# A change to a kernel

A Trainium2 kernel in raw Bass. Each change is traced through the code before it is run; then its result is given, and at the end why.

## The inputs

From the reference program:

~~~python
D_MODEL = 1024
BATCH = 1
SEQ = 256
DEPTH = 1
DEC_BATCH = 8
DEC_SEQ = 16
PAST_LEN = 128
CHUNK = 64
Q_BLOCK = 128
N_MEM = 256
H_R = 4
DK_R = 64
DV_R = 128
ROPE_BASE = 10000.0
H_F = 8
D_F = 64
H_M = 4
D_M = 128
N_BRANCH = 3
N_GROUPS = 4
E_PER_GROUP = 8
D_EXPERT = 256
TOP_K = 2
EPS = 1e-6
RQK_W = H_R * DK_R
RV_W = H_R * DV_R
FOX_W = H_F * D_F
MEM_W = H_M * D_M
GATE_W = N_BRANCH * D_MODEL
SPLIT_SIZES = (RQK_W, RQK_W, RV_W, RV_W, FOX_W, FOX_W, FOX_W, H_F, MEM_W, GATE_W)
SPLIT_POINTS = tuple(sum(SPLIT_SIZES[:i + 1]) for i in range(len(SPLIT_SIZES) - 1))
N_IN = sum(SPLIT_SIZES)
kernel_name = 'hybrid_retention_fox_hmoe_stream_step'
F32 = jnp.float32
~~~

The reference program's inputs, by name, type and shape:

~~~text
x_prompt: float32 [1, 256, 1024]
x_sample: float32 [8, 16, 1024]
state_ret: float32 [1, 8, 4, 64, 128]
cache_fox_k: float32 [1, 8, 128, 8, 64]
cache_fox_v: float32 [1, 8, 128, 8, 64]
cache_fox_logf: float32 [1, 8, 128, 8]
cache_mem_k: float32 [1, 8, 256, 4, 128]
cache_mem_v: float32 [1, 8, 256, 4, 128]
mem_prompt: float32 [1, 256, 1024]
g_norm1: float32 [1, 1024]
w_in: float32 [1, 1024, 6664]
b_forget: float32 [1, 8]
g_fox_q: float32 [1, 64]
g_fox_k: float32 [1, 64]
g_mem_q: float32 [1, 128]
g_mem_in: float32 [1, 1024]
w_mem_kv: float32 [1, 1024, 1024]
g_mem_k: float32 [1, 128]
g_ret_out: float32 [1, 128]
w_br_ret: float32 [1, 512, 1024]
w_br_fox: float32 [1, 512, 1024]
w_br_mem: float32 [1, 512, 1024]
w_out: float32 [1, 1024, 1024]
g_norm2: float32 [1, 1024]
w_route_group: float32 [1, 1024, 4]
b_route_group: float32 [1, 4]
w_route_expert: float32 [1, 1024, 32]
b_route_expert: float32 [1, 32]
w_exp_gate: float32 [1, 4, 8, 1024, 256]
w_exp_up: float32 [1, 4, 8, 1024, 256]
w_exp_down: float32 [1, 4, 8, 256, 1024]
~~~

## The kernel

This version passes the check below. Parts that the changes do not touch are left out, as marked.

~~~python
from contextlib import ExitStack
import numpy as np
import concourse.bass as bass
from concourse import mybir
ALU = mybir.AluOpType
ACT = mybir.ActivationFunctionType
F32 = mybir.dt.float32
F32R = mybir.dt.float32r
AX = mybir.AxisListType.X
P = 128
D = 1024
KT = D // P
T = 3
TOK = T * P
SEQ, NB, NI, PAST, NMEM = 256, 8, 16, 128, 256
HR, HF, HM = 4, 8, 4
NG, NE, DE = 4, 8, 256
EPS = 1e-6
BIG = 1e30
GRAN = 2 * 512
CHUNKS = ([("mem", 8, 2)] * 2 + [("in", 8, 3)] * 7 + [("gate", 8, 3)] * 6 + [("br", 4, 3)] * 6 + [("out", 8, 3)] * 2)
C_MK, C_MV, C_RQK, C_RV, C_RG, C_FQ, C_FK, C_MQ, C_FV = range(9)
C_GATE, C_BR, C_OUT = 9, 15, 21
FIRST = [sum(c[1] // 2 for c in CHUNKS[:i]) for i in range(len(CHUNKS) + 1)]
NGRAN = FIRST[-1]
RAW_SLOTS, PART_SLOTS, PIECES = 4, 3, 18
CONST = {}
# ... lines 28 to 33 left out
N_CONST = _at
# ... lines 35 to 40 left out
CAP = P // 2
NR = NG * NE + NG
PAIRS = NG * NE // 2
QUADS = NG * NE // 4
GAIN = {}
# ... lines 46 to 49 left out
N_GAIN = _at
# ... lines 51 to 58 left out
    def granule(g):
        nonlocal split
        while split < min(g + 1 + ahead, NGRAN):
            s.append(("split", split))
            split += 1
        s.append(("k", g))
        s.extend(prep.get(g, []))
# ... lines 66 to 86 left out
    def gate(evacs=s):
        g = next(gates)
        granule(g)
        if g + 1 in FIRST:
            evacs.append(("evac", chunk_at[g]))
# ... lines 92 to 110 left out
    def opened(i):
        s.append(("unit_S", i))
    def turned(i, two):
        s.append(("unit_p", i))
    def values(i, two):
        s.extend(("unit_v", i + x) for x in range(1 + two))
    def pair(i, before, row):
        opened(i)
        if before is not None:
            turned(before, True)
        if row is not None:
            s.append(("unit_o", row))
        s.extend(("unit_s", i + x) for x in range(2))
        s.extend(("unit_w", i + x) for x in range(2))
        gate()
        if before is not None:
            values(before, True)
# ... lines 128 to 157 left out
    def merge(g):
        s.append(("merge", chunk_at[g]))
# ... lines 160 to 205 left out
def moe_schedule():
    s = []
    held = {}
    def plain(what, a, j=0):
        s.append((what, a, j, None, None))
    def step(what, a, j, bank):
        s.append((what, a, j, bank, held.get(bank)))
        held[bank] = (what, a, j)
    plain("pick_group", 0)
    plain("best", 0, 0)
    plain("info", 0)
    plain("best", 0, 1)
    step("compact", 0, 0, 0)
    step("compact", 0, 1, 1)
    s.append(("compact_low", 0, 0, 0, None))
    plain("slots", 0)
    plain("info", 1)
    plain("pick_half", 0, 0)
    s.append(("compact_low", 0, 1, 1, None))
    for j in range(2):
        step("gather_half", 0, j, 5 + j)
    plain("pick_half", 0, 1)
# ... lines 228 to 251 left out
        def ring_step(what, a, j):
            step(what, a, j, ring[0])
            ring.reverse()
# ... lines 255 to 290 left out
def program(nc, io):
    steps, units = schedule()
    moe = moe_schedule()
    NU = len(units)
    ctx = ExitStack()
    with ctx:
        base = (nc.sbuf_base + 31) // 32 * 32
        def at(name, shape, offset, dt=F32):
            return nc.alloc_sbuf_tensor_at(name, shape, dt, offset=base + offset)
        def sem(name):
            return ctx.enter_context(nc.semaphore(name))
        KB = 1024
# ... lines 303 to 319 left out
        def cst(name):
            a, n = CONST[name]
            return const[:, a:a + n]
        def gn(name):
            a, n = GAIN[name]
            return gain[:, a:a + n]
        used = [0]
        def sm(n):
            a = used[0]
            used[0] += n
            assert used[0] <= 560
            return small[:, a:a + n]
        ident = cst("ident")
        gk = sm(24)
# ... lines 334 to 343 left out
        ss2, rstd2, newton = sm(6), sm(3), sm(24)
# ... lines 345 to 348 left out
        x2 = at("x2", [P, T, D], o_h + 12 * KB)
# ... lines 350 to 356 left out
        h2T = at("h2T", [P, KT, TOK], o_z + 96 * KB)
# ... lines 358 to 374 left out
        NF_ROWS = P
# ... lines 376 to 408 left out
        sq_scratch = at("sq_scratch", [P, 512], o_z + 108 * KB)
# ... lines 410 to 414 left out
        NRT = 1344
        rt = at("rt", [P, NRT], o_ot + 12 * KB + 512)
        overflow = at("overflow", [1, 8], o_ot + 12 * KB + 512 + 4 * NRT, mybir.dt.int32)
        info_parts = at("info_parts", [P, T, 6, 2], o_ot + 12 * KB + 512 + 4 * NRT + 32, F32R)
# ... lines 419 to 439 left out
        def cst2(name):
            a, n = CONST2[name]
            return const2[:, a:a + n]
        x2_kept = nc.dram_tensor("x2_kept", [P, T, D], F32, kind="Internal").ap()
        ps = ctx.enter_context(nc.psum_tensor("banks", [P, 8, 512], F32))
# ... lines 445 to 456 left out
        gate_ready, br_mul, br_add, mt_ready, mt_hi, mt_evac, x2_ready, ss2_ready, rstd2_ready = (sem(n) for n in ("gate_ready", "br_mul", "br_add", "mt_ready", "mt_hi", "mt_evac", "x2_ready", "ss2_ready", "rstd2_ready"))
        x2t_lg_ready, x2t_even, x2t_odd, route_in, route_exp, taken_ready, rank_ready, info_in = (sem(n) for n in ("x2t_lg_ready", "x2t_even", "x2t_odd", "route_in", "route_exp", "taken_ready", "rank_ready", "info_in"))
# ... lines 459 to 475 left out
            def __init__(self, eng, s):
                self.eng, self.s, self.n = eng, s, 0
            def __call__(self, ins):
                self.n += 1
                ins.then_inc(self.s, 1)
                self.eng.wait_ge(self.s, self.n)
        I32 = mybir.dt.int32
        def piece_of(e, part):
            return 6 * (e // 2) + 2 * part + e % 2
        def second_in(c):
            return (mem_or_second_k if c % 6 // 2 == 1 else mem_or_second_v)[c % 2]
        def wait_second(pe, c):
            pe.wait_ge(second_in(c), 80)
        def wait_piece(pe, c):
            pe.wait_ge(piece_in[c % PIECES], 16 * (c // PIECES + 1 + (c >= PIECES and c % PIECES < 2)))
        def rsqrt(dve, chain, out, x, n):
            tmp = newton[:, 0:n]
            chain(dve.tensor_scalar(tmp.bitcast(I32), x.bitcast(I32), 1, None, ALU.logical_shift_right))
            chain(dve.tensor_scalar(out.bitcast(I32), tmp.bitcast(I32), -1.0, float(0x5F3759DF), ALU.mult, ALU.add))
            for step in range(3):
                chain(dve.tensor_tensor(tmp, out, out, ALU.mult))
                chain(dve.scalar_tensor_tensor(tmp, tmp, -0.5, x, ALU.mult, ALU.mult))
                ins = dve.scalar_tensor_tensor(out, tmp, 1.5, out, ALU.add, ALU.mult)
                if step < 2:
                    chain(ins)
            return ins
        def bank_of(c, t):
            if c < C_GATE:
                return ((0, 1), (2, 3), (4, 5, 6), (7, 0, 1), (2, 3, 4), (5, 6, 7), (0, 1, 2), (3, 4, 5), (0, 1, 2))[c][t]
            if c < C_BR + 4:
                return t
            return 3 * ((c - C_BR + 1) % 2) + t
        def last_user(c, t):
            for b in range(c - 1, -1, -1):
                for u in range(CHUNKS[b][2]):
                    if bank_of(b, u) == bank_of(c, t):
                        return b, u
            return None
        def wait_bank(pe, c, t):
            if last_user(c, t) is None:
                return
            b, u = last_user(c, t)
            if b >= C_BR:
                pe.wait_ge(br_mul, 3 * (b - C_BR) + u + 1)
            elif u == CHUNKS[b][2] - 1:
                pe.wait_ge(acc_evac, b + 1)
            else:
                pe.wait_ge(tile_evac[u], b + 1 if u == 0 else b - 1)
        chunk_of = [c for c in range(len(CHUNKS)) for _ in range(FIRST[c], FIRST[c + 1])]
        Z_OF = {C_FQ: 0, C_FK: 1, C_RV: 2, C_RG: 3, C_RQK: 4, C_FV: 5, C_MQ: 6}
        GATE_SLOT = [0, 1, 6, 4, 2, 3]
        TURN_BANK = [6, 7, 6, 7, 6, 7, 3, 4]
        LOGITS = 5
        RET_O, RET_T = (6, 7, 5, 3), (4, 6, 7, 5)
        MERGED_BANK = (6, 7, 3, 4, 6, 7, 0, 1)
        turns = [(name, j) for name in ("rqk", "fq", "fk", "mq", "mk") for j in range(4)]
        GAMMA_N = [float((1.0 - 2.0 ** (-5.0 - h)) ** NI) for h in range(HR)]
        SINGLE = [u[0] != "foxp" or u[1] % 2 == 1 for u in units]
        ROWED = [u[0] in ("foxs", "mems") for u in units]
        LAST_FOX = max(j for j, u in enumerate(units) if u[0] == "foxs")
        def group_of(i):
            return sum(SINGLE[:i])
        def row_unit(i):
            return sum(ROWED[:i])
        def last_of(i):
            return SINGLE[i]
        NGROUP = group_of(NU - 1) + 1
        rqk, rv, rg, fq, fk, fv, mq = (z[:, Z_OF[c], :, :] for c in (C_RQK, C_RV, C_RG, C_FQ, C_FK, C_FV, C_MQ))
        POSTED = {C_MK: 1, C_RQK: 2, C_RG: 3, C_FQ: 4, C_FK: 5, C_MQ: 6}
        NORMS = {C_MK: (mk[:, :, :], 8, P, "mem_k", 0), C_FQ: (fq, 24, 64, "fox_q", 1), C_FK: (fk, 24, 64, "fox_k", 2), C_MQ: (mq, 12, P, "mem_q", 3)}
        last_norm = [C_MK, C_FQ, C_FK, C_MQ]
        def fox_slot(b):
            return (3, 2, 0, 1)[b % 4]
        def doubled(i):
            return units[i][0] in ("foxp", "memp")
        def keys(i):
            return P if units[i][0] == "foxp" and units[i][2] == 0 else 256
        def turn_wait(eng, j):
            eng.wait_ge(odd_turned if j % 2 else even_turned, j // 2 + 1)
        def turn_out(eng, copy, i):
            name, j = turns[i]
            eng.wait_ge(turn_ready, i + 1)
            dst = {"rqk": rqkT, "fq": fqT, "fk": fkT, "mq": mqT, "mk": mkT}[name]
            n = NMEM if name == "mk" else TOK
            scale = {"fq": 64 ** -0.5, "mq": P ** -0.5}.get(name, 1.0)
            copy(dst[:, j, :], ps[:, 3 + i % 5, 0:n], scale).then_inc(odd_turned if i % 2 else even_turned, 1)
        zq = at("zq", [P, T * 512], o_work + 16 * KB)
        scratch = at("scratch", [P, 2, D], o_work)
# ... lines 564 to 568 left out
        def R(n):
            a = rt_used[0]
            rt_used[0] += n
            return rt[:, a:a + n]
# ... lines 573 to 588 left out
        def v(a, n):
            return a.rearrange("p (t n) -> p t n", t=T) if n else a
        def wide(a, n):
            return a.unsqueeze(2).to_broadcast([P, T, n])
        def first_best(dve, chain, values, n, mx, tmp, tmp_mx, onehot, rev):
            chain(dve.tensor_reduce(mx, values, AX, ALU.max))
            chain(dve.tensor_tensor(v(tmp, n), values, wide(mx, n), ALU.is_equal))
            chain(dve.tensor_tensor(v(tmp, n), v(tmp, n), v(cst(rev), n), ALU.mult))
            chain(dve.tensor_reduce(tmp_mx, v(tmp, n), AX, ALU.max))
            chain(dve.tensor_tensor(v(onehot, n), v(tmp, n), wide(tmp_mx, n), ALU.is_equal))
        def route_group(dve, chain):
            dve.wait_ge(x2t_lg_ready, KT + 1)
            L = v(r_l, 36)
            for t in range(T):
                ins = dve.scalar_tensor_tensor(L[:, t, :], ps[:, LOGITS, 36 * t:36 * t + 36], rstd2[:, t:t + 1], gn("route"), ALU.mult, ALU.add)
            chain(ins)
            first_best(dve, chain, L[:, :, 0:4], 4, r_m4, r_t4, r_x4, r_oh, "rev4")
            taken = taken_b[:, :].rearrange("p (t n) -> p t n", t=T)
            dve.tensor_copy(taken[:, :, 32:36], v(r_oh, 4)).then_inc(taken_ready, 1)
            x4 = r_x[:, 0:96].rearrange("p (t e g) -> p t e g", t=T, e=NE)
            chain(dve.tensor_tensor(x4, L[:, :, 4:36].rearrange("p t (g e) -> p t e g", g=NG), v(r_oh, 4).unsqueeze(2).to_broadcast([P, T, NE, NG]), ALU.mult))
            dve.tensor_reduce(v(r_le, 8), x4, AX, ALU.add)
            dve.wait_ge(s_route_in, 32)
            dve.tensor_copy(info_parts[:, :, 4, 0], cst2("token_row"))
            chain(dve.tensor_copy(info_parts[:, :, 5, 0], rstd2))
            dve.tensor_tensor(info_parts[:, :, 5, 1], rstd2, info_parts[:, :, 5, 0].bitcast(F32), ALU.subtract).then_inc(info_in, 1)
            dve.wait_ge(rank_ready, 1)
            rank = ps[:, 6, T * NR:T * NR + 4 * T].rearrange("p (t n) -> p t n", t=T)
            pos, mine = v(r_t4, 4), v(r_d4, 4)
            dve.tensor_tensor(pos, rank, v(cst2("first_slot"), 36)[:, :, 32:36], ALU.add)
            chain(dve.scalar_tensor_tensor(mine, rank, float(P), v(r_oh, 4), ALU.is_lt, ALU.mult))
            chain(dve.tensor_tensor(pos, pos, mine, ALU.mult))
            chain(dve.tensor_reduce(r_slots.rearrange("p (t r) -> p t r", t=T)[:, :, 2], pos, AX, ALU.add))
        def route_best(dve, chain, j):
# ... lines 623 to 632 left out
            dve.tensor_tensor(v(r_d4, 4), v(r_l, 36)[:, :, 0:4], wide(r_m4, 4), ALU.subtract)
            dve.tensor_tensor(r_d2, r_m2, r_m1, ALU.subtract).then_inc(route_in, 1)
        def route_slots(dve, chain):
            dve.wait_ge(rank_ready, 2)
            rank = v(ps[:, 6, 0:T * NR], NR)[:, :, 0:32]
            pos = v(r_pos, NR)[:, :, 0:32]
            chain(dve.tensor_tensor(pos, rank, v(cst2("first_slot"), NR)[:, :, 0:32], ALU.add))
            chain(dve.scalar_tensor_tensor(pos, rank, float(CAP), pos, ALU.is_lt, ALU.mult))
            x3 = r_x[:, 0:64 * T].rearrange("p (t r e) -> p t r e", t=T, r=2)
            chain(dve.tensor_tensor(x3, r_member[:, :, 0:2, 0:32], pos.unsqueeze(2).to_broadcast([P, T, 2, 32]), ALU.mult))
            slots = r_slots.rearrange("p (t r) -> p t r", t=T)[:, :, 0:2]
            chain(dve.tensor_reduce(slots, x3, AX, ALU.add))
            dve.tensor_copy(info_parts[:, :, 0:2, 0], slots).then_inc(info_in, 1)
            dve.tensor_scalar(v(r_keep, NR)[:, :, 0:32], rank, float(CAP), None, ALU.is_lt)
        def route_weights(dve, chain):
# ... lines 648 to 656 left out
            chain(dve.tensor_copy(info_parts[:, :, 2:4, 0], w))
            dve.tensor_tensor(info_parts[:, :, 2:4, 1], w, info_parts[:, :, 2:4, 0].bitcast(F32), ALU.subtract).then_inc(info_in, 1)
            chain(dve.tensor_scalar(r_full[0:1, :], r_full[0:1, :], float(CAP), None, ALU.is_gt))
            dve.scalar_tensor_tensor(overflow[0:1, 0:1], r_full_g[0:1, :], float(P), r_full[0:1, :], ALU.is_gt, ALU.max).then_inc(overflow_ready, 1)
        def overflow_weights(dve, chain):
            over = r_over.rearrange("p (t n) -> p t n", t=T)
            lost = r_x[:, 0:T]
            chain(dve.tensor_scalar(over, r_keep.rearrange("p (t n) -> p t n", t=T)[:, :, 0:32], -1.0, 1.0, ALU.mult, ALU.add))
            chain(dve.tensor_scalar(lost, r_slots.rearrange("p (t r) -> p t r", t=T)[:, :, 2], 0.0, None, ALU.is_equal))
            chain(dve.tensor_tensor(over, over, lost.unsqueeze(2).to_broadcast([P, T, NG * NE]), ALU.max))
            for r, r_wr in enumerate((r_w1, r_w2)):
                m_e = r_member[:, :, r, 0:32]
                chain(dve.tensor_tensor(m_e, m_e, over, ALU.mult))
                chain(dve.tensor_tensor(m_e, m_e, r_wr.unsqueeze(2).to_broadcast([P, T, NG * NE]), ALU.mult))
            chain(dve.tensor_tensor(over, r_member[:, :, 0, 0:32], r_member[:, :, 1, 0:32], ALU.add))
        def xs_of(p, k):
            if p < 2:
                return (xs_odd if k // 4 else xs_even), 2 * p + k // 2 % 2 + 1
            return (xs_odd if k // 2 % 2 else xs_even), 2 * (p // 2) + 2 + k // 4 + 1
        def rows_of(g):
            return g + 1
        def group_of_info(i):
            return max(i - 2, 0)
        def rows_fetched(g):
            return (g + 1) // 2 if g % 2 else g // 2
        def if_overflow(eng):
            eng.wait_ge(overflow_ready, 1)
            return eng.If(eng.value_load(overflow[0:1, 0:1], min_val=0, max_val=1))
        @block.sync
        def _(sp):
            def load(dst, src, s):
                sp.dma_start(dst, src).then_inc(s, 16)
            def granule(g):
                old = g - RAW_SLOTS
                if old >= 0:
                    sp.wait_ge(lo_ready, old + 2)
                load(raw[:, g % RAW_SLOTS, :], io["wstream"][g], raw_in[g % RAW_SLOTS])
            def load_piece(c):
                pair, part, e = c // 6, c % 6 // 2, 2 * (c // 6) + c % 2
                if c >= PIECES:
                    old = c - PIECES
                    sp.wait_ge((gu_half, gu_ready, dn_ready)[old % 6 // 2], old // 6 + (1 if old % 6 // 2 else 2))
                load(piece[c % PIECES][:, :], io["wexp"][e, :, 2048 * part:2048 * part + 2048], piece_in[c % PIECES])
            def load_half(c, half):
                part, e, old = c % 6 // 2, 2 * (c // 6) + c % 2, c - PIECES
                sp.wait_ge((gu_half, gu_ready, dn_ready)[old % 6 // 2], old // 6 + (1 if old % 6 // 2 else 2))
                src = io["wexp"][e, :, 2048 * part:2048 * part + 2048]
                dst, s = piece[c % PIECES], second_in(c) if half else piece_in[c % PIECES]
                if part == 1:
                    load(dst[:, 1024 * half:1024 * half + 1024], src[:, 1024 * half:1024 * half + 1024], s)
                else:
                    cols = slice(512 * half, 512 * half + 512)
                    load(dst[:, :].rearrange("p (f d) -> p f d", f=2)[:, :, cols], src.rearrange("p (f d) -> p f d", f=2)[:, :, cols], s)
# ... lines 710 to 718 left out
            for kind, *arg in steps:
# ... lines 720 to 778 left out
                elif kind == "residual" and i == 1:
                    sp.wait_ge(x2_ready, 2 * T)
                    sp.dma_start(io["y"][:, :, 512:1024], x2[:, :, 512:1024]).then_inc(s_x2, 16)
                    sp.dma_start(x2_kept[:, :, 512:1024], x2[:, :, 512:1024]).then_inc(s_x2, 16)
                elif kind == "turn_merged" and i == 1:
                    sp.wait_ge(gran_used, FIRST[C_OUT])
                    load(wr[:, :, :], io["wr"], s_route_in)
                    load(const2[:, :], io["const2"], s_route_in)
            sp.wait_ge(gran_used, NGRAN)
            for c in range(12, 6 * PAIRS):
                if c == 15:
# ... lines 790 to 816 left out
                sp.wait_ge(ov_acc, 6 * NG * NE + 1)
                sp.dma_start(io["y"], ov_y[:, :, :]).then_inc(s_x2, 16)
                sp.wait_ge(s_x2, 128)
            with sp.Else():
                pass
            sp.wait_ge(s_y, 16 * NG + 16)
        @block.scalar
        def _(act):
            for kind, *arg in steps:
                i = arg[0] if arg else 0
                if kind == "prep_mem":
                    act.wait_ge(s_memT[min(i // 2, 1)], 16 if i >= 2 else 32)
                    act.activation(memT_hi[:, i, :], memT[:, i, :], ACT.Copy, scale=gk[:, 8 + i:9 + i]).then_inc(act_hi, 1)
                elif kind == "prep_x":
                    act.wait_ge(s_xT_ffw, 32)
                    act.activation(hT_hi[:, i, :], xT[:, i, :], ACT.Copy, scale=gk[:, i:i + 1]).then_inc(act_hi, 1)
                elif kind == "prep_ff":
                    act.wait_ge(s_xT_ffw, 32)
                    act.activation(ffw_hi, ffw.rearrange("p (k n) -> p k n", n=8), ACT.Copy).then_inc(act_hi, 1)
                elif kind == "norm1":
                    act.wait_ge(s_memT[1], 32)
                    for t in range(2):
                        act.activation(scratch[:, t, :], memtok[:, t, :], ACT.Square, accum_out=ss[:, 3 + t:4 + t]).then_inc(ss_ready, 1)
                    act.wait_ge(s_xtok_gain, 32)
                    for t in range(T):
                        act.wait_ge(ss_ready, 1 + t)
                        act.activation(scratch[:, t % 2, :], xtok[:, t, :], ACT.Square, accum_out=ss[:, t:t + 1]).then_inc(ss_ready, 1)
                elif kind == "split":
                    act.wait_ge(raw_in[i % RAW_SLOTS], 16 * (i // RAW_SLOTS + 1))
# ... lines 846 to 969 left out
                elif kind == "turn_merged":
                    for j in range(4 * i, 4 * i + 4):
                        act.wait_ge(mt_ready, j + 1)
                        act.activation(mT_hi[:, j, :], ps[:, MERGED_BANK[j], 0:TOK], ACT.Copy).then_inc(mt_hi, 1)
                elif kind == "squares2":
                    act.wait_ge(u_oe, NGROUP)
                    for t in range(T):
                        act.wait_ge(x2_ready, T * i + t + 1)
                        if 3 * i + t:
                            act.wait_ge(ss2_ready, 3 * i + t)
                        act.activation(sq_scratch[:, :], x2[:, t, 512 * i:512 * i + 512], ACT.Square, accum_out=ss2[:, 3 * i + t:3 * i + t + 1]).then_inc(ss2_ready, 1)
                elif kind == "turn_x2":
                    for j in range(4 * i + 1, 4 * i + 4, 2):
                        act.wait_ge(x2t_lg_ready, j + 1)
                        act.activation(h2T[:, j, :], ps[:, TURN_BANK[j], 0:TOK], ACT.Copy, scale=gk[:, 16 + j:17 + j]).then_inc(x2t_odd, 1)
                elif kind == "x_parts":
                    if i == 0:
                        act.activation(neg_ident[:, :], ident, ACT.Copy, scale=-1.0)
                        act.wait_ge(lo_ready, NGRAN)
                    act.wait_ge(x2_ready, T * i + T)
                    for t in range(T):
                        act.activation(x_hi[i][t][:, :], x2[:, t, 512 * i:512 * i + 512], ACT.Copy).then_inc(xhi_ready, 1)
                    if i == 1:
                        for t in range(T):
                            act.wait_ge(xlo_psum, t + 1)
                            act.activation(x_lo[i][t][:, :], ps[:, t, :], ACT.Copy).then_inc(xparts_ready, 1)
            for what, a, j, bank, _ in moe:
# ... lines 997 to 1000 left out
                elif what == "compact":
                    act.wait_ge(compact_done, j + 1)
                    act.wait_ge(info_out, 1)
                    act.activation(xg_hi[:, 512 * j:512 * j + 512], ps[:, bank, :], ACT.Copy, scale=r_mine[:, 5:6]).then_inc(xg_hi_ready, 1)
                elif what == "rows":
                    act.wait_ge(rows_ready, rows_of(a))
# ... lines 1007 to 1010 left out
                elif what == "split_rows":
# ... lines 1012 to 1014 left out
                    for n in range(2):
                        cols = slice(512 * n, 512 * n + 512)
                        act.activation(xg_hi[:, cols], xrow[a % 2][:, cols], ACT.Copy, scale=r_mine[:, 5:6]).then_inc(xg_hi_ready, 1)
                elif what == "gather" and j % 2 == 0:
                    act.wait_ge(gather_done, 4 * a + j + 1)
# ... lines 1020 to 1059 left out
        def _(dve):
            chain = Chain(dve, dve_step)
            for kind, *arg in steps:
# ... lines 1063 to 1191 left out
                elif kind == "parts":
                    dve.wait_ge(ot_hi, i + 1)
                    dve.tensor_tensor(oT_lo[:, i, :], oT[:, i, :], oT_hi[:, i, :].bitcast(F32), ALU.subtract).then_inc(ot_lo, 1)
                elif kind == "turn_merged":
                    for j in range(4 * i, 4 * i + 4):
                        dve.wait_ge(mt_hi, j + 1)
                        dve.tensor_tensor(mT_lo[:, j, :], ps[:, MERGED_BANK[j], 0:TOK], mT_hi[:, j, :].bitcast(F32), ALU.subtract).then_inc(mt_evac, 1)
                elif kind == "residual":
                    if i == 0:
# ... lines 1201 to 1203 left out
                    for t in range(T):
                        if t < 2:
                            dve.wait_ge(out_tile, 2 * i + t + 1)
                        else:
                            dve.wait_ge(gran_used, FIRST[C_OUT + i + 1])
                        dve.tensor_tensor(x2[:, t, 512 * i:512 * i + 512], ps[:, bank_of(C_OUT + i, t), :], x2[:, t, 512 * i:512 * i + 512], ALU.add).then_inc(x2_ready, 1)
                elif kind == "turn_x2":
                    for j in range(4 * i, 4 * i + 4, 2):
                        dve.wait_ge(x2t_lg_ready, j + 1)
                        dve.tensor_scalar(h2T[:, j, :], ps[:, TURN_BANK[j], 0:TOK], gk[:, 16 + j:17 + j], None, ALU.mult).then_inc(x2t_even, 1)
                elif kind == "norm2":
                    dve.wait_ge(ss2_ready, 2 * T)
                    chain(dve.tensor_tensor(ss2[:, 0:T], ss2[:, 0:T], ss2[:, T:2 * T], ALU.add))
                    chain(dve.tensor_scalar(ss2[:, 0:T], ss2[:, 0:T], 1.0 / D, EPS, ALU.mult, ALU.add))
                    rsqrt(dve, chain, rstd2, ss2[:, 0:T], T).then_inc(rstd2_ready, 1)
                    dve.wait_ge(rstd2_ready, 1)
                elif kind == "x_parts" and i == 0:
                    for t in range(T):
                        dve.wait_ge(xhi_ready, t + 1)
                        dve.tensor_tensor(x_lo[i][t][:, :], x2[:, t, 0:512], x_hi[i][t][:, :].bitcast(F32), ALU.subtract).then_inc(xparts_ready, 1)
                elif kind == "route":
                    route_group(dve, chain)
            for what, a, j, bank, _ in moe:
# ... lines 1227 to 1237 left out
                elif what == "compact_low":
                    dve.wait_ge(xg_hi_ready, j + 1)
                    cols = slice(512 * j, 512 * j + 512)
                    dve.scalar_tensor_tensor(xg_lo[:, cols], ps[:, bank, :], r_mine[:, 5:6], xg_hi[:, cols].bitcast(F32), ALU.mult, ALU.subtract).then_inc(xg_lo_ready, 1)
                elif what == "keep_rows":
                    for n in range(2):
# ... lines 1244 to 1345 left out
        def _(pool):
            chain = Chain(pool, pool_step)
            def store(dst, src, s):
                pool.dma_start(dst, src).then_inc(s, 16)
# ... lines 1350 to 1457 left out
                    pool.tensor_tensor(z[:, GATE_SLOT[c % 2], 0, :], z[:, GATE_SLOT[c % 2], 0, :], z[:, GATE_SLOT[c], 0, :], ALU.add).then_inc(br_add, 1)
                elif kind == "logits" and i == 0:
                    pool.wait_ge(s_route_in, 32)
                    pool.wait_ge(u_v, NU)
                    pool.tensor_copy(before_b[:, :], cst2("before"))
                    pool.tensor_copy(ones_b[:, :], cst("ones")).then_inc(qb_tables_ready, 1)
            y_rows = io["y"].rearrange("p t d -> (p t) d")
            y_halves = io["y"].rearrange("p t (n d) -> (p t n) d", n=2)
            for what, a, j, bank, _ in moe:
                if what == "pick_group" and a:
                    pool.wait_ge(compact_done, 2)
                    pool.wait_ge(info_done, a + 2)
                    member = r_slots.rearrange("p (t r) -> p t r", t=T)
# ... lines 1471 to 1484 left out
                elif what == "rows_in":
# ... lines 1486 to 1489 left out
                    pool.indirect_dma_start(xrow[a % 2][:, :], None, y_rows, bass.IndirectOffsetOnAxis(ap=r_rows[:, 2 * a:2 * a + 1], axis=0),
                                            bounds_check=TOK - 1, oob_is_err=False).then_inc(s_xrow[a % 2], 16)
                elif what == "rows_back":
                    if a + 1 < NG:
# ... lines 1494 to 1497 left out
                    for n in range(2) if a + 1 == NG else ():
                        pool.wait_ge(acc_done, 2 * a + 3 + n)
                        pool.indirect_dma_start(y_halves, bass.IndirectOffsetOnAxis(ap=r_halves[:, n:n + 1], axis=0), xrow[a % 2][:, 512 * n:512 * n + 512], None,
                                                bounds_check=2 * TOK - 1, oob_is_err=False).then_inc(s_y, 16)
                    if a + 1 < NG:
                        pool.indirect_dma_start(y_rows, bass.IndirectOffsetOnAxis(ap=r_rows[:, 2 * a + 1:2 * a + 2], axis=0), xrow[a % 2][:, :], None,
                                                bounds_check=TOK - 1, oob_is_err=False).then_inc(s_y, 16)
            pool.wait_ge(s_out, 16 * 4)
            pool.wait_ge(s_fk_out, 16)
        @block.tensor
        def _(pe):
            mm = nc.tensor.matmul
            def parts(out, xh, xl, wh, wl, start, stop):
                mm(out, xh, wh, start=start, stop=False, skip_group_check=True)
                mm(out, xh, wl, start=False, stop=False, skip_group_check=True)
                return mm(out, xl, wh, start=False, stop=stop, skip_group_check=True)
            def token_ranks(part, c0, n, out):
                kw = dict(skip_group_check=True)
                pe.wait_ge(taken_ready, part + 1)
                pe.wait_ge(qb_tables_ready, NB + NB // 2 + 1)
                for t in range(T):
                    for u in range(t + 1):
                        mm(ps[:, 6, out[t]:out[t] + n], before_b[:, :] if u == t else ones_b[:, :], taken_b[:, NR * u + c0:NR * u + c0 + n], start=u == 0, stop=u == t, **kw)
                for u in range(T):
                    ins = mm(ps[0:1, 7, c0:c0 + n], ones_b[:, 0:1], taken_b[:, NR * u + c0:NR * u + c0 + n], start=u == 0, stop=u == 2, **kw)
                ins.then_inc(rank_ready, 1)
            halved = {a[0] for k, *a in steps if k == "k2"}
            def second_low(t):
                pe.wait_ge(xhi_ready, T + t + 1)
                mm(ps[:, t, :], ident, x2[:, t, 512:1024], start=True, stop=False, skip_group_check=True)
                mm(ps[:, t, :], neg_ident[:, :], x_hi[1][t][:, :], start=False, stop=True, skip_group_check=True).then_inc(xlo_psum, 1)
            for kind, *arg in steps:
                i = arg[0] if arg else 0
                if kind in ("k", "k2"):
                    c = chunk_of[i]
                    what, kt, nt = CHUNKS[c]
# ... lines 1534 to 1537 left out
                    if c in (0, C_RQK):
                        pe.wait_ge(act_lo, (KT if c else 0) + 2 * (i - FIRST[c]) + 2)
                    if what == "br":
                        pe.wait_ge(ot_lo, 4 * ((c - C_BR) // 2) + 2 * (i - FIRST[c]) + 2)
                    if what == "out":
                        pe.wait_ge(mt_evac, max(4 * (c - C_OUT) + 4, 2 * (i - FIRST[c]) + 2))
                    for kk in ((0,) if kind == "k" else (1,)) if i in halved else range(2):
                        pe.wait_ge(lo_ready, 1 if i == 0 and kk == 0 else i + 2)
                        k = 2 * (i - FIRST[c]) + kk
                        first, last = k == 0, k == kt - 1
                        cols = slice(512 * kk, 512 * kk + 512)
                        for t in range(nt):
                            tok = slice(t * P, t * P + P)
                            acc = ps[:, bank_of(c, t), :]
                            if first:
                                wait_bank(pe, c, t)
                            xh, xl = {"mem": (memT_hi, memT_lo), "br": (oT_hi, oT_lo), "out": (mT_hi, mT_lo)}.get(what, (hT_hi, hT_lo))
                            j = 4 * ((c - C_BR) // 2) + k if what == "br" else k
# ... lines 1556 to 1762 left out
                elif kind == "turn_x2":
                    pe.wait_ge(mt_evac, 8)
                    if i == 0:
                        pe.wait_ge(x2_ready, T)
                        for j in range(4):
                            if j >= 2:
                                pe.wait_ge(x2t_odd if j % 2 else x2t_even, j // 2)
                            for t in range(T):
                                ins = nc.tensor.transpose(ps[:, TURN_BANK[j], t * P:(t + 1) * P], x2[:, t, j * P:(j + 1) * P], ident)
                            ins.then_inc(x2t_lg_ready, 1)
                    else:
                        pe.wait_ge(x2t_even, 2)
                        pe.wait_ge(x2t_odd, 2)
                        for t in range(T):
                            pe.wait_ge(x2_ready, T + t + 1)
                            for j in range(4, 8):
                                ins = nc.tensor.transpose(ps[:, TURN_BANK[j], t * P:(t + 1) * P], x2[:, t, j * P:(j + 1) * P], ident)
                                if t == T - 1:
                                    ins.then_inc(x2t_lg_ready, 1)
                elif kind == "logits":
                    pe.wait_ge(s_route_in, 32)
                    for k in range(4 * i, 4 * i + 4):
                        pe.wait_ge(x2t_odd if k % 2 else x2t_even, k // 2 + 1)
                        for t in range(T):
                            ins = mm(ps[:, LOGITS, 36 * t:36 * t + 36], h2T[:, k, t * P:(t + 1) * P], wr[:, k, :], start=k == 0 and t == 0, stop=k == KT - 1, skip_group_check=True)
                    if i:
                        ins.then_inc(x2t_lg_ready, 1)
                elif kind == "x_parts" and i == 1:
                    second_low(0)
                elif kind == "route":
                    token_ranks(0, 32, 4, [T * NR + 4 * t for t in range(T)])
                    second_low(1)
                    second_low(2)
            kw = dict(skip_group_check=True)
            def unread_passes(n):
                for _ in range(n):
                    mm(ps[:, 2, :], pick_g[:, 0, :], x_hi[0][0][:, :], start=True, stop=True, **kw)
            def bank_free(old):
                if old is None:
# ... lines 1802 to 1813 left out
            for what, a, j, b0, old in moe:
# ... lines 1815 to 1822 left out
                elif what == "info":
                    pe.wait_ge(info_in, min(a, 2) + 1)
                    pe.wait_ge(info_out, a)
                    pe.wait_ge(pick_group, group_of_info(a) + 1)
# ... lines 1827 to 1944 left out
def constants():
    a = np.zeros((P, N_CONST), np.float64)
    p = np.arange(P)
    def put(name, x):
        o, n = CONST[name]
        a[:, o:o + n] = x.reshape(P, n)
# ... lines 1951 to 1968 left out
    scale = 64 ** -0.5
# ... lines 1970 to 1979 left out
    put("rev4", np.tile(4.0 - np.arange(4), (P, T)))
    put("rev8", np.tile(8.0 - np.arange(8), (P, T)))
# ... lines 1982 to 1990 left out
    for name, x in (("before", (p[None, :] > p[:, None]).astype(float)), ("iota1", np.tile(np.arange(512) + 1, (P, 1))),
                    ("slot", P * np.arange(4)[None, :] + p[:, None] + 1), ("token_row", T * p[:, None] + np.arange(T)[None, :] + 1),
                    ("first_slot", np.tile(first, (P, T))), ("caps", np.tile(caps, (P, T)))):
# ... lines 1994 to 1997 left out
OUTS = [("y", (P, T, D)), ("fox_k", (P, T, 512)), ("fox_v", (P, T, 512)), ("logf", (P, T * 8)), ("mem_k", (P, 2, 512)), ("mem_v", (P, 2, 512)),
        ("state_s", (P, 4, HR, P)), ("state_p", (P, 2, P))]
def kernel(**inputs):
# ... lines 2001 to 2006 left out
    def by_token(a, t):
        return c(a.reshape(t, P, -1).transpose(1, 0, 2))
    def turned(a):
        return c(a.reshape(-1, KT, P).transpose(2, 1, 0))
    def granules(w):
        k, n = w.shape
        return w.reshape(k // 256, 2, P, n // 512, 512).transpose(3, 0, 2, 1, 4).reshape(-1, P, GRAN)
# ... lines 2014 to 2022 left out
    gk = np.concatenate([g[n].reshape(KT, P).T for n in ("g_norm1", "g_mem_in", "g_norm2")], axis=1)
# ... lines 2024 to 2031 left out
    arrays = {
        "xT": turned(x), "xtok": by_token(x, T), "memT": turned(mem), "memtok": by_token(mem, 2), "gk": c(gk), "gain": c(np.tile(gain, (P, 1))),
        "const": const, "const2": const2, "dtab": dtab, "qtab": qtab, "ffw": c(wff.reshape(KT, P, 8).transpose(1, 0, 2).reshape(P, 64)),
        "logc": c(np.tile(g["cache_fox_logf"][0].transpose(1, 0, 2).reshape(P, 64), (1, 2))), "wstream": c(np.concatenate(stream)),
# ... lines 2036 to 2041 left out
    io = {k: nc.dram_tensor(f"in_{k}", v.shape, mybir.dt.from_np(v.dtype), kind="ExternalInput").ap() for k, v in arrays.items()}
    io.update({k: nc.dram_tensor(f"out_{k}", s, F32, kind="ExternalOutput").ap() for k, s in OUTS})
# ... lines 2044 to 2046 left out
    def rows(a):
        return a.transpose(1, 0, 2).reshape(a.shape[0] * a.shape[1], -1)
# ... lines 2049 to 2057 left out
~~~

## The check

Each version is built for the chip and then run in the instruction-level simulator with its race detector on. The run must end, and the outputs must be finite and agree with the reference within bounds. A version can fail by a data race, a semaphore race, a deadlock, NaN or inf, wrong values, a read of memory that it has not written, or a refusal by the build. The simulator fills memory that was never written with NaN and refuses most reads of bytes that still belong to an earlier tile.

## Change 1, to the kernel above

~~~diff
--- before.py
+++ after.py
@@ -1,4 +1,5 @@
 from contextlib import ExitStack
+from itertools import product
 import numpy as np
 import concourse.bass as bass
 from concourse import mybir
@@ -217,8 +218,8 @@
     plain("best", 0, 1)
     step("compact", 0, 0, 0)
     step("compact", 0, 1, 1)
+    plain("slots", 0)
     s.append(("compact_low", 0, 0, 0, None))
-    plain("slots", 0)
     plain("info", 1)
     plain("pick_half", 0, 0)
     s.append(("compact_low", 0, 1, 1, None))
@@ -492,12 +493,13 @@
             tmp = newton[:, 0:n]
             chain(dve.tensor_scalar(tmp.bitcast(I32), x.bitcast(I32), 1, None, ALU.logical_shift_right))
             chain(dve.tensor_scalar(out.bitcast(I32), tmp.bitcast(I32), -1.0, float(0x5F3759DF), ALU.mult, ALU.add))
-            for step in range(3):
-                chain(dve.tensor_tensor(tmp, out, out, ALU.mult))
-                chain(dve.scalar_tensor_tensor(tmp, tmp, -0.5, x, ALU.mult, ALU.mult))
-                ins = dve.scalar_tensor_tensor(out, tmp, 1.5, out, ALU.add, ALU.mult)
-                if step < 2:
-                    chain(ins)
+            chain(dve.tensor_tensor(tmp, out, out, ALU.mult))
+            chain(dve.tensor_tensor(tmp, tmp, x, ALU.mult))
+            chain(dve.scalar_tensor_tensor(tmp, tmp, -10.0 / 3.0, tmp, ALU.add, ALU.mult))
+            chain(dve.scalar_tensor_tensor(out, tmp, 5.0, out, ALU.add, ALU.mult))
+            chain(dve.tensor_tensor(tmp, out, out, ALU.mult))
+            chain(dve.scalar_tensor_tensor(tmp, tmp, -0.5 * 0.375 ** 3, x, ALU.mult, ALU.mult))
+            ins = dve.scalar_tensor_tensor(out, tmp, 0.5625, out, ALU.add, ALU.mult)
             return ins
         def bank_of(c, t):
             if c < C_GATE:
@@ -597,7 +599,7 @@
             chain(dve.tensor_reduce(tmp_mx, v(tmp, n), AX, ALU.max))
             chain(dve.tensor_tensor(v(onehot, n), v(tmp, n), wide(tmp_mx, n), ALU.is_equal))
         def route_group(dve, chain):
-            dve.wait_ge(x2t_lg_ready, KT + 1)
+            dve.wait_ge(x2t_lg_ready, KT + 5)
             L = v(r_l, 36)
             for t in range(T):
                 ins = dve.scalar_tensor_tensor(L[:, t, :], ps[:, LOGITS, 36 * t:36 * t + 36], rstd2[:, t:t + 1], gn("route"), ALU.mult, ALU.add)
@@ -609,9 +611,6 @@
             chain(dve.tensor_tensor(x4, L[:, :, 4:36].rearrange("p t (g e) -> p t e g", g=NG), v(r_oh, 4).unsqueeze(2).to_broadcast([P, T, NE, NG]), ALU.mult))
             dve.tensor_reduce(v(r_le, 8), x4, AX, ALU.add)
             dve.wait_ge(s_route_in, 32)
-            dve.tensor_copy(info_parts[:, :, 4, 0], cst2("token_row"))
-            chain(dve.tensor_copy(info_parts[:, :, 5, 0], rstd2))
-            dve.tensor_tensor(info_parts[:, :, 5, 1], rstd2, info_parts[:, :, 5, 0].bitcast(F32), ALU.subtract).then_inc(info_in, 1)
             dve.wait_ge(rank_ready, 1)
             rank = ps[:, 6, T * NR:T * NR + 4 * T].rearrange("p (t n) -> p t n", t=T)
             pos, mine = v(r_t4, 4), v(r_d4, 4)
@@ -820,6 +819,13 @@
             with sp.Else():
                 pass
             sp.wait_ge(s_y, 16 * NG + 16)
+        def last_turned(j):
+            return ps[:, j % 2, P * (j // 2 - 2):P * (j // 2 - 1)]
+        def squares(act, i, t):
+            act.wait_ge(x2_ready, T * i + t + 1)
+            if 3 * i + t:
+                act.wait_ge(ss2_ready, 3 * i + t)
+            act.activation(sq_scratch[:, :], x2[:, t, 512 * i:512 * i + 512], ACT.Square, scale=D ** -0.5, accum_out=ss2[:, 3 * i + t:3 * i + t + 1]).then_inc(ss2_ready, 1)
         @block.scalar
         def _(act):
             for kind, *arg in steps:
@@ -973,15 +979,18 @@
                         act.activation(mT_hi[:, j, :], ps[:, MERGED_BANK[j], 0:TOK], ACT.Copy).then_inc(mt_hi, 1)
                 elif kind == "squares2":
                     act.wait_ge(u_oe, NGROUP)
-                    for t in range(T):
-                        act.wait_ge(x2_ready, T * i + t + 1)
-                        if 3 * i + t:
-                            act.wait_ge(ss2_ready, 3 * i + t)
-                        act.activation(sq_scratch[:, :], x2[:, t, 512 * i:512 * i + 512], ACT.Square, accum_out=ss2[:, 3 * i + t:3 * i + t + 1]).then_inc(ss2_ready, 1)
+                    for t in range(T - i):
+                        squares(act, i, t)
                 elif kind == "turn_x2":
+                    n = TOK - P * i
                     for j in range(4 * i + 1, 4 * i + 4, 2):
                         act.wait_ge(x2t_lg_ready, j + 1)
-                        act.activation(h2T[:, j, :], ps[:, TURN_BANK[j], 0:TOK], ACT.Copy, scale=gk[:, 16 + j:17 + j]).then_inc(x2t_odd, 1)
+                        act.activation(h2T[:, j, 0:n], ps[:, TURN_BANK[j], 0:n], ACT.Copy, scale=gk[:, 16 + j:17 + j]).then_inc(x2t_odd, 1)
+                    if i:
+                        squares(act, 1, T - 1)
+                        for j in (5, 7):
+                            act.wait_ge(x2t_lg_ready, KT + 4)
+                            act.activation(h2T[:, j, n:TOK], last_turned(j), ACT.Copy, scale=gk[:, 16 + j:17 + j]).then_inc(x2t_odd, 1)
                 elif kind == "x_parts":
                     if i == 0:
                         act.activation(neg_ident[:, :], ident, ACT.Copy, scale=-1.0)
@@ -1208,13 +1217,17 @@
                             dve.wait_ge(gran_used, FIRST[C_OUT + i + 1])
                         dve.tensor_tensor(x2[:, t, 512 * i:512 * i + 512], ps[:, bank_of(C_OUT + i, t), :], x2[:, t, 512 * i:512 * i + 512], ALU.add).then_inc(x2_ready, 1)
                 elif kind == "turn_x2":
+                    n = TOK - P * i
                     for j in range(4 * i, 4 * i + 4, 2):
                         dve.wait_ge(x2t_lg_ready, j + 1)
-                        dve.tensor_scalar(h2T[:, j, :], ps[:, TURN_BANK[j], 0:TOK], gk[:, 16 + j:17 + j], None, ALU.mult).then_inc(x2t_even, 1)
+                        dve.tensor_scalar(h2T[:, j, 0:n], ps[:, TURN_BANK[j], 0:n], gk[:, 16 + j:17 + j], None, ALU.mult).then_inc(x2t_even, 1)
+                    if i:
+                        for j in (4, 6):
+                            dve.wait_ge(x2t_lg_ready, KT + 3)
+                            dve.tensor_scalar(h2T[:, j, n:TOK], last_turned(j), gk[:, 16 + j:17 + j], None, ALU.mult).then_inc(x2t_even, 1)
                 elif kind == "norm2":
                     dve.wait_ge(ss2_ready, 2 * T)
-                    chain(dve.tensor_tensor(ss2[:, 0:T], ss2[:, 0:T], ss2[:, T:2 * T], ALU.add))
-                    chain(dve.tensor_scalar(ss2[:, 0:T], ss2[:, 0:T], 1.0 / D, EPS, ALU.mult, ALU.add))
+                    chain(dve.scalar_tensor_tensor(ss2[:, 0:T], ss2[:, 0:T], EPS, ss2[:, T:2 * T], ALU.add, ALU.add))
                     rsqrt(dve, chain, rstd2, ss2[:, 0:T], T).then_inc(rstd2_ready, 1)
                     dve.wait_ge(rstd2_ready, 1)
                 elif kind == "x_parts" and i == 0:
@@ -1461,6 +1474,11 @@
                     pool.wait_ge(u_v, NU)
                     pool.tensor_copy(before_b[:, :], cst2("before"))
                     pool.tensor_copy(ones_b[:, :], cst("ones")).then_inc(qb_tables_ready, 1)
+                elif kind == "route":
+                    pool.wait_ge(rstd2_ready, 1)
+                    pool.tensor_copy(info_parts[:, :, 4, 0], cst2("token_row"))
+                    chain(pool.tensor_copy(info_parts[:, :, 5, 0], rstd2))
+                    pool.tensor_tensor(info_parts[:, :, 5, 1], rstd2, info_parts[:, :, 5, 0].bitcast(F32), ALU.subtract).then_inc(info_in, 1)
             y_rows = io["y"].rearrange("p t d -> (p t) d")
             y_halves = io["y"].rearrange("p t (n d) -> (p t n) d", n=2)
             for what, a, j, bank, _ in moe:
@@ -1522,9 +1540,11 @@
                     ins = mm(ps[0:1, 7, c0:c0 + n], ones_b[:, 0:1], taken_b[:, NR * u + c0:NR * u + c0 + n], start=u == 0, stop=u == 2, **kw)
                 ins.then_inc(rank_ready, 1)
             halved = {a[0] for k, *a in steps if k == "k2"}
+            def second_whole(t):
+                pe.wait_ge(x2_ready, T + t + 1)
+                mm(ps[:, t, :], ident, x2[:, t, 512:1024], start=True, stop=False, skip_group_check=True)
             def second_low(t):
                 pe.wait_ge(xhi_ready, T + t + 1)
-                mm(ps[:, t, :], ident, x2[:, t, 512:1024], start=True, stop=False, skip_group_check=True)
                 mm(ps[:, t, :], neg_ident[:, :], x_hi[1][t][:, :], start=False, stop=True, skip_group_check=True).then_inc(xlo_psum, 1)
             for kind, *arg in steps:
                 i = arg[0] if arg else 0
@@ -1541,12 +1561,13 @@
                         pe.wait_ge(ot_lo, 4 * ((c - C_BR) // 2) + 2 * (i - FIRST[c]) + 2)
                     if what == "out":
                         pe.wait_ge(mt_evac, max(4 * (c - C_OUT) + 4, 2 * (i - FIRST[c]) + 2))
-                    for kk in ((0,) if kind == "k" else (1,)) if i in halved else range(2):
+                    halves = ((0,) if kind == "k" else (1,)) if i in halved else range(2)
+                    for kk, tiles in product(halves, (range(nt),)) if i < NGRAN - 1 else [(h, (t,)) for t in range(nt) for h in halves]:
                         pe.wait_ge(lo_ready, 1 if i == 0 and kk == 0 else i + 2)
                         k = 2 * (i - FIRST[c]) + kk
                         first, last = k == 0, k == kt - 1
                         cols = slice(512 * kk, 512 * kk + 512)
-                        for t in range(nt):
+                        for t in tiles:
                             tok = slice(t * P, t * P + P)
                             acc = ps[:, bank_of(c, t), :]
                             if first:
@@ -1776,22 +1797,26 @@
                         for t in range(T):
                             pe.wait_ge(x2_ready, T + t + 1)
                             for j in range(4, 8):
-                                ins = nc.tensor.transpose(ps[:, TURN_BANK[j], t * P:(t + 1) * P], x2[:, t, j * P:(j + 1) * P], ident)
-                                if t == T - 1:
+                                to = ps[:, TURN_BANK[j], t * P:(t + 1) * P] if t < T - 1 else last_turned(j)
+                                ins = nc.tensor.transpose(to, x2[:, t, j * P:(j + 1) * P], ident)
+                                if t:
                                     ins.then_inc(x2t_lg_ready, 1)
                 elif kind == "logits":
                     pe.wait_ge(s_route_in, 32)
-                    for k in range(4 * i, 4 * i + 4):
-                        pe.wait_ge(x2t_odd if k % 2 else x2t_even, k // 2 + 1)
-                        for t in range(T):
+                    for tiles in ((range(T),) if i == 0 else ((0, 1), (2,))):
+                        for k, t in product(range(4 * i, 4 * i + 4), tiles):
+                            pe.wait_ge(x2t_odd if k % 2 else x2t_even, k // 2 + (3 if i and t == T - 1 else 1))
                             ins = mm(ps[:, LOGITS, 36 * t:36 * t + 36], h2T[:, k, t * P:(t + 1) * P], wr[:, k, :], start=k == 0 and t == 0, stop=k == KT - 1, skip_group_check=True)
                     if i:
                         ins.then_inc(x2t_lg_ready, 1)
                 elif kind == "x_parts" and i == 1:
+                    second_whole(0)
                     second_low(0)
                 elif kind == "route":
+                    second_whole(1)
                     token_ranks(0, 32, 4, [T * NR + 4 * t for t in range(T)])
                     second_low(1)
+                    second_whole(2)
                     second_low(2)
             kw = dict(skip_group_check=True)
             def unread_passes(n):
~~~

### Trace

1. Hunks in order.
- Import of `product`.
- `moe_schedule`: `slots` moves ahead of the first `compact_low`.
- `rsqrt`: new polynomial on `newton`, `out`, `x`.
- `route_group`: wait raised to `KT + 5`; three writes of `info_parts` columns 4 and 5 removed, with one `info_in` increment.
- New helpers `last_turned` (banks 0 and 1) and `squares` (scale `D ** -0.5`).
- ACT `squares2` and `turn_x2`: the tile 2 square moves; h2T is copied in two parts.
- DVE `turn_x2` likewise; `norm2` shortened.
- Pool `route`: the three `info_parts` writes appear here.
- PE: `second_whole` split off `second_low`; tile-major loop for the last granule; transposes of tile 2 go to banks 0 and 1; `logits` split by tile; `route` reordered.

2. `rsqrt` by hand. With u = x·y², `(u - 10/3)*u`, then `(tmp + 5.0)*out`, gives y(u² − 10u/3 + 5). That is 8/3 of y(15/8 − 10u/8 + 3u²/8), the third-order step; call the latter y1. Next, `tmp` = (64/9)y1² · (−0.5 · 27/512)x = −0.1875·x·y1². Then (0.5625 + tmp)·(8/3)y1 = y1(1.5 − 0.5·x·y1²), a correct Newton step. A 3.4% starting error becomes about 1e-4, then about 1.5e-8. Each dependent op but the last is chained, and the last is returned as before. Values hold.

3. Sum of squares: `Square` of x·D^-0.5 sums to the half-row's share of the mean. `(ss2[0:3] + EPS) + ss2[3:6]` equals the old two-op result.

4. `x2t_lg_ready` recounted. `turn_x2` 0 gives 4. In `turn_x2` 1, `if t:` gives 5 to 8 at t=1 for j=4..7, then 9 to 12 at t=2. `logits` 1 gives 13 = `KT + 5`, the new DVE wait. The copies wait `j + 1` = 5, 6, 7, 8, each posted by the t=1 transpose of that j; PE completes in program order, so t=0 is in too. They read 0:256 of banks 6, 7, 3, 4, while tile 2 goes elsewhere, so no write meets these reads.

5. `last_turned`: j=4 is bank 0 cols 0:128, j=6 bank 0 cols 128:256, j=5 and j=7 the same columns of bank 1. DVE waits 11, the increment of t=2, j=6, the last bank 0 write. ACT waits 12, the last bank 1 write. While DVE reads bank 0, PE writes j=7 into bank 1. Were banks 0 and 1 free? `bank_of(22, t)` = 3·(8 % 2)+t = 0, 1, 2, read by `residual` 1. The transposes of t=2 follow `pe.wait_ge(x2_ready, T + t + 1)` = 6, all residual reads done. Free.

6. `x2t_even` and `x2t_odd`: 2 each from part 0, 4 after the first copies, 6 after the last. `logits` 1: tiles 0 and 1 wait 3, 3, 4, 4 for k=4..7; tile 2 waits 5, 5, 6, 6. k=4 tile 2 needs the fifth even copy, which is j=4; k=7 needs the sixth odd, which is j=7. For i=0 the wrapper yields `range(T)` whole, with waits 1, 1, 2, 2. Only the first matmul has `start`, and each later column set is accumulated in order in bank 5.

7. Next writer of bank 0 is `second_whole(0)`, which waits only `x2_ready` 4 and no longer `xhi_ready` first. Could it overwrite `last_turned(4)` or `last_turned(6)` before DVE reads them? If `x_parts` 1 follows `logits` 1 on PE, the waits for `x2t_even` 6 and `x2t_odd` 6 lie in between and close it. The step order is in left-out lines. For bank 1, `second_whole(1)` sits in `route`, whose result depends on the logits already being issued; closed the same way. Bank 2 needs `x2_ready` 6, which `second_whole(2)` waits for.

8. The open accumulation in bank 1 spans `token_ranks`, whose `start=True` matmuls touch banks 6 and 7. `first_mm` clears only its own bank (the Trainium skill, "PSUM — Partial Sum Buffer"). `second_low(1)` therefore adds to `second_whole(1)`. ACT reads bank 0 meanwhile, a different bank.

9. Tile 2 square on ACT: `squares2` 1 runs t=0,1 (`ss2_ready` 4, 5); `turn_x2` 1 runs t=2, which waits 5 and posts 6. Does `norm2` form a cycle with this? ACT needs `x2t_lg_ready` 8 first, from PE, which needs `x2t_even` 2, `x2t_odd` 2 and `x2_ready`. None of these needs `norm2` or the part-1 DVE copies, so even `norm2` first on DVE ends. `squares2` 1 must precede `turn_x2` 1 on ACT; that order is in left-out lines. `sq_scratch` at 108 KB starts exactly where h2T ends (96 + 12).

10. Last granule: `product(halves, (range(nt),))` keeps the old order for all others. For `NGRAN - 1` the order is t0:k6,k7, t1:k6,k7, t2:k6,k7. Each bank still gets k ascending, and `stop` falls on k7. DVE can read bank 0 while PE writes banks 1 and 2. The lines posting `out_tile` and `gran_used` are left out; the final matmul remains t=2, k=7.

11. Pool now writes `info_parts`. `rstd2_ready` 1 covers rstd2; const2 was waited on in Pool `logits` 0. The second copy is chained before the subtraction reads it, and each core works on its own partitions. Operands are all SBUF, legal for Pool. The bytes: rstd2 implies all `x2_ready` counts, so the branch and output matmuls are over.

12. `info_in` now has two posting engines. Can DVE's increment stand in for Pool's at the first `info` wait of 1? DVE posts in `route_slots` after `rank_ready` 2. That needs `token_ranks` part 1 on PE, behind `taken_ready` 2. The PE handler is left out; the ranks need both expert choices, so it belongs to `slots`, after `info` 0 in the list. Under that order Pool's post is seen by PE before DVE's post can exist, and waits 2 and 3 are then DVE's alone, in order.

13. Removed chain in `route_group`: `tensor_reduce` of `r_le` is unchained, but the chained `mine` op on the same strict-FIFO engine covers it before `route_best`. `pos` has no pending writer of `r_t4`, since `first_best` chained it.

14. Moving `slots`: DVE waits `rank_ready` 2 before `xg_hi_ready` 1. PE's ranks come after `compact`, and ACT's `compact` needs `info_out` 1 and `compact_done`, neither produced by `compact_low`. No cycle. `pick_half` still follows `slots`, so bank 6 reads stay ahead of it.

15. Weighing: every printed count and bank agrees. The riskiest new access is `second_whole(0)` on bank 0, closed by the `logits` 1 waits of 6 if that step is first. Next is the shared `info_in`, closed through PE's order. A left-out wait on `x2t_lg_ready` at the old count would be the remaining danger. The forecast is that the version passes.

Verdict before the run: it passes the check (chance of passing: 77 in 100).

### Result

The version passed the check. It also gave the right result on a Trainium2 chip.

## Why change 1 passed

A near version failed with a data race:

~~~text
PsumBankConflict: PSUM bank conflict (core 0): DVE READ(banks) and the earlier PE WRITE(banks) both use PSUM bank 0, partitions 0-31, and nothing orders them: the earlier instruction is PE instruction #2010 and engine DVE is only synchronized with PE instructions through #2008.
Prior Instruction I-6255 :  PE Matmult out=[dt.float32@banks_set+128:[[4096, 128], [1, 128]]] in=[dt.float32@const_49_set:[[2112, 128], [1, 128]], dt.float32@x2_56_set+2816:[[3072, 128], [1, 128]]] start_tensor_calc=True stop_tensor_calc=True is_transpose=True tile_size=(128, 128) tile_position=(0, 0)  update:S[x2t_lg_ready]++1
[cut]
~~~

From that version to this one:

~~~diff
--- before.py
+++ after.py
@@ -990,5 +990,5 @@
                         squares(act, 1, T - 1)
                         for j in (5, 7):
-                            act.wait_ge(x2t_lg_ready, j + 5)
+                            act.wait_ge(x2t_lg_ready, KT + 4)
                             act.activation(h2T[:, j, n:TOK], last_turned(j), ACT.Copy, scale=gk[:, 16 + j:17 + j]).then_inc(x2t_odd, 1)
                 elif kind == "x_parts":
@@ -1224,5 +1224,5 @@
                     if i:
                         for j in (4, 6):
-                            dve.wait_ge(x2t_lg_ready, j + 5)
+                            dve.wait_ge(x2t_lg_ready, KT + 3)
                             dve.tensor_scalar(h2T[:, j, n:TOK], last_turned(j), gk[:, 16 + j:17 + j], None, ALU.mult).then_inc(x2t_even, 1)
                 elif kind == "norm2":
~~~

The easiest place to break is the pair of columns that share a PSUM bank. `last_turned(j)` puts tile 2 of j=4 and j=6 in bank 0, and of j=5 and j=7 in bank 1. PE posts `x2t_lg_ready` 9, 10, 11, 12 for j=4 to 7.

DVE waits `KT + 3` = 11 before reading either half of bank 0. ACT waits `KT + 4` = 12 before bank 1. Each count is the last transpose into that bank, so no transpose into it remains in flight.

The near version had `j + 5`. For j=4 that is 9, enough for the data of j=4 but not for the j=6 write into the same bank. The message shows this. PE #2010 writes `banks_set+128` and reads `x2_56_set+2816`, which is 2·1024 + 6·128: tile 2, j=6. DVE was synchronized only through #2008, two transposes earlier, so the read is likely the j=4 copy.

Disjoint columns do not help. The rule, from the PSUM page and the message, is that ordering goes by bank and 32-partition quadrant, not by address. ACT's old wait of 10 for j=5 left the same gap against j=7; the printed message does not name it.

The later `second_whole(0)` write is kept off bank 0 by the tile 2 logits waits, `k // 2 + 3`, up to 6, provided those logits come first on PE.

The trace in hindsight. Step 5 decided it: it set DVE's 11 and ACT's 12 against the last writes of banks 0 and 1, which is the protection the near version lacked. Step 15 ranked `second_whole(0)` as the riskiest access, while the near failure was at the copies step 5 had closed. Steps 7, 9, 10, 12 and 14 rested partly on left-out lines: the step order, the posts of `out_tile` and `gran_used`, and the PE handlers. The pass settles for the check that no conflict or deadlock follows from the `logits` and `x_parts` order, the shared `info_in`, or any unseen wait on `x2t_lg_ready`. The correct chip result is separate evidence.

To carry over. When a change packs several transposes into one PSUM bank read by another engine, check that the first read waits for the last write into that bank and quadrant, or that each later write waits for the read, not merely that the read waits for the write of its own columns.
